# A change to a kernel

A Trainium2 kernel in raw Bass. Each change is traced through the code before it is run; then its result is given, and at the end why.

## The inputs

From the reference program:

~~~python
D_MODEL = 1024
BATCH = 1
SEQ = 512
DEPTH = 2
A_HEADS = 8
A_HEAD_DIM = 64
IDX_HEADS = 8
IDX_DIM = 64
TOPK_MAX = 256
B_HEADS = 8
Q_RANK = 256
KV_RANK = 128
NOPE_DIM = 64
ROPE_DIM = 32
V_DIM = 64
ROPE_THETA = 10000.0
NUM_BUCKETS = 32
MAX_DISTANCE = 128
D_FF = 2816
CONV_WIDTH = 3
Q_BLOCK = 128
LN_EPS = 1e-5
RMS_EPS = 1e-6
DEEPNORM_ALPHA = (2 * DEPTH) ** 0.25
DEEPNORM_BETA = (8 * DEPTH) ** -0.25
A_WIDTH = A_HEADS * A_HEAD_DIM
B_WIDTH = B_HEADS * V_DIM
SPLIT_SIZES = (A_WIDTH, A_WIDTH, A_WIDTH, IDX_HEADS * IDX_DIM, IDX_DIM, IDX_HEADS,
               Q_RANK, KV_RANK, ROPE_DIM, D_MODEL, D_MODEL)
IN_WIDTH = sum(SPLIT_SIZES)
CHUNK = 64
N_A_LAYERS = DEPTH // 2
N_B_LAYERS = DEPTH - N_A_LAYERS
RET_HEADS = 8
RET_QK_DIM = D_MODEL // RET_HEADS
RET_V_DIM = 2 * RET_QK_DIM
RET_QK_WIDTH = RET_HEADS * RET_QK_DIM
RET_WIDTH = RET_HEADS * RET_V_DIM
RET_IN_WIDTH = 2 * RET_QK_WIDTH + 2 * RET_WIDTH
DIFF_HEADS = 8
DIFF_V_DIM = 2 * DIFF_HEAD_DIM
EPS = 1e-6
def setup_inputs(seed=0):
    out = dict(first_inputs(seed))
    for name, value in second_inputs(seed + 1).items():
        if name != "x":
            out[name + "_2"] = value
    return out
def setup_inputs(seed=0):
    import zlib
    import numpy as np
    out = dict(_drawn_inputs(seed))
    spreads = {}
    factors = {'rel_bias': 8.0,
     'b_ada': 4.835,
     'q_norm_g': 8.0,
     'kv_norm_g': 8.0,
     'conv_b': 8.0,
     'kv_norm_2': 3.154,
     'lam_q2_2': 25.488,
     'lam_k2_2': 200.0,
     'sub_norm_b_2': 119.314,
     'lam_k1_2': 4.104}
    for name, (base, spread) in spreads.items():
        noise = np.random.default_rng([zlib.crc32(name.encode()), seed]).standard_normal(out[name].shape)
        drawn = base * np.exp(spread * noise) if base else spread * noise
        out[name] = jnp.asarray(drawn.astype(out[name].dtype))
    for name, factor in factors.items():
        out[name] = (out[name] * factor).astype(out[name].dtype)
    return out
~~~

## The kernel

This version passes the check below. Parts that the changes do not touch are left out, as marked.

~~~python
import math
from contextlib import ExitStack
import numpy as np
import concourse.bass as bass
from concourse import mybir
fp32 = mybir.dt.float32
fp32r = mybir.dt.float32r
bf16 = mybir.dt.bfloat16
i32 = mybir.dt.int32
ALU = mybir.AluOpType
ACT = mybir.ActivationFunctionType
P = 128
D = 1024
S = 512
DEPTH = 2
KD = D // P
NB = S // P
H = 8
HD = 64
# ... lines 20 to 25 left out
ALPHA = (2 * DEPTH) ** 0.25
# ... lines 27 to 29 left out
SLOT = 2048
GSLOT = 11 * P
KB = 1024
SLOT_IDX, SLOT_QK, SLOT_VA, SLOT_GATE, SLOT_UQ, SLOT_UKV, SLOT_BR, SLOT_OUT, SLOT_UP, SLOT_DOWN, SLOTS = (
    0, 4, 8, 10, 18, 19, 20, 24, 28, 50, 66)
TILE_IDX, TILE_QK, TILE_VA, TILE_GATE, TILE_UQ, TILE_UK, TILE_UV, TILE_BR, TILE_OUT, TILE_UP, TILE_DOWN, TILES = (
    0, 8, 16, 20, 36, 44, 48, 52, 68, 76, 120, 128)
HALVES = 9
SLOT2_Q, SLOT2_V, SLOT2_GATE, SLOT2_OUTA, SLOT2_K2, SLOT2_V2, SLOT2_Q2, SLOT2_G2, SLOT2_OUTB, SLOTS2 = (
    0, 8, 16, 24, 32, 36, 40, 44, 48, 52)
TILE2_Q, TILE2_V, TILE2_GATE, TILE2_OUTA, TILE2_K2, TILE2_V2, TILE2_Q2, TILE2_G2, TILE2_OUTB, TILES2 = (
    0, 16, 32, 48, 56, 64, 72, 80, 88, 96)
P_ADA, P_LN1G, P_LN1B, P_LN2G, P_LN2B, P_QN, P_KVN, P_CW, P_CB, P_IW, NP1 = (
    0, 48, 56, 64, 72, 80, 82, 83, 83 + 3 * 44, 83 + 4 * 44, 83 + 4 * 44 + 64)
Q_PRE, Q_POST, Q_KVN, Q_SUB, Q_LAM, NP2 = 0, 16, 32, 40, 41, 41 + 256
C_ID, C_ONE, C_MEAN, C_TRI, C_THR, C_INV, C_SGN, C_LNE, C_RMSE, C_SEL, NC = (
# ... lines 46 to 70 left out
    for at, half in ((D_RC, 64), (D_DC, 32)):
# ... lines 72 to 75 left out
    for at, half in ((D_SW1, 64), (D_SW2, 32)):
# ... lines 77 to 84 left out
def build(nc, a):
    ctx = ExitStack()
    with ctx:
        base = -(-nc.sbuf_base // 64) * 64
        def sb(name, shape, at, dt=fp32):
            return nc.alloc_sbuf_tensor_at(name, shape, dt, offset=base + int(at))
        def sem(name):
            return ctx.enter_context(nc.semaphore(name))
        x = sb("x", [P, KD, S], 0)
        w_raw = [sb(f"w_raw{i}", [P, SLOT], (16 + 8 * i) * KB) for i in range(2)]
        w_hi = [sb(f"w_hi{i}", [P, SLOT], (32 + 8 * i) * KB, fp32r) for i in range(2)]
        w_lo = [sb(f"w_lo{i}", [P, SLOT], (48 + 8 * i) * KB, fp32r) for i in range(2)]
        h_hi = sb("h_hi", [P, KD, S], 64 * KB, fp32r)
        h_lo = sb("h_lo", [P, KD, S], 80 * KB, fp32r)
        at = 96 * KB
        fixed = {}
        def keep(name, cols, dt=fp32):
            nonlocal at
            fixed[name] = sb(name, [P, cols], at, dt)
            at += -(-cols * 4 // 32) * 32
            return fixed[name]
# ... lines 106 to 108 left out
        par = [keep(f"par{i}", NP1) for i in range(DEPTH)]
        assert at - par_at >= 4 * S
        par2 = keep("par2", NP2)
        mod = [keep(f"mod{i}", 48) for i in range(DEPTH)]
        csilu = keep("csilu", 8)
        iw_tok = keep("iw_tok", 32)
        nmax = keep("nmax", 64)
        esum = keep("esum", 64)
# ... lines 117 to 122 stand in the diff
        ln_eps, rms_eps = ck[:, C_LNE:C_LNE + 1], ck[:, C_RMSE:C_RMSE + 1]
        gates = sb("gates", [P, 16, S], 109 * KB)
# ... lines 125 to 146 left out
        m_hi = sb("m_hi", [P, KD, S], 141 * KB, fp32r)
        m_lo = sb("m_lo", [P, KD, S], 157 * KB, fp32r)
# ... lines 149 to 152 left out
        cv = [sb(f"cv{i}", [P, S], 197 * KB + 2 * 2080 + 2048 * i) for i in range(2)]
        ytmp = [sb(f"ytmp{i}", [P, S], (88 + 2 * i) * KB) for i in range(2)]
# ... lines 155 to 160 stand in the diff
        step_m = [sb(f"step_m{i}", [P, S], (175 + i) * KB, bf16) for i in range(8)]
        wb = [sb(f"wb{i}", [P, 4, P], (183 + i) * KB, bf16) for i in range(3)]
# ... lines 163 to 199 left out
        banks = [ctx.enter_context(nc.psum_tensor(f"bank{i}", [P, 512], fp32)) for i in range(8)]
# ... lines 201 to 204 left out
        w_hi_done = sem("w_hi_done")
        w_ready = sem("w_ready")
        tile_done = sem("tile_done")
        tile_evac = sem("tile_evac")
# ... lines 209 to 213 left out
        ada_mod = sem("ada_mod")
# ... lines 215 to 223 left out
        h_hid = sem("h_hid")
        h_ready = sem("h_ready")
# ... lines 226 to 250 left out
        br_hi = sem("br_hi")
# ... lines 252 to 262 stand in the diff
        u_mul = sem("u_mul")
# ... lines 264 to 291 left out
        def tdone(l, t):
            return TILE_PRE + l * TILES + t + 1
        def slot_no(l, m):
            return l * SLOTS + m
        def hidx(l, which):
            return 2 * l + which
# ... lines 298 to 304 left out
        def _(sp):
# ... lines 306 to 326 left out
            def weights_loop(l, m, count, src, at):
                with sp.Fori(0, count // 2) as it:
                    for s in range(2):
                        sp.wait_ge(w_ready, it * 2 + (slot_no(l, m) + s - 1))
                        cols = src.shape[-1]
# ... lines 332 to 339 left out
            for l in range(DEPTH):
# ... lines 341 to 368 left out
                weights_loop(l, SLOT_BR, SLOT_DOWN - SLOT_BR, ws, SLOT_BR - 1)
                for f in range(KD + 1):
# ... lines 371 to 380 stand in the diff
            weights(2, 0, ws[0])
            weights(2, 1, ws[1])
            sp.wait_ge(std_done, 2 * DEPTH)
            sp.dma_start(rope[:, :], tab[:, D_RC:D_DC]).then_inc(tab_loaded, 16)
            sp.dma_start(mean_w, tab[:, D_SW1:D_SW2]).then_inc(tab_loaded, 16)
            sp.wait_ge(x_ready, KD * 2 * DEPTH)
# ... lines 387 to 394 left out
            sp.dma_start(mean_w, tab[:, D_SW2:D_BLK]).then_inc(tab_loaded, 16)
            sp.dma_start(causal, tab[:, D_BLK:D_DEC]).then_inc(tab_loaded, 16)
            weights_loop(2, SLOT2_OUTA, SLOTS2 - SLOT2_OUTA, ws, SLOT2_OUTA)
            for j in range(KD):
                sp.wait_ge(x_ready, (2 * DEPTH + 1) * KD + j + 1)
                sp.dma_start(a["out"][j], x[:, j, :]).then_inc(stored, 16)
# ... lines 401 to 406 stand in the diff
                        r = (first + s) % 2
# ... lines 408 to 424 stand in the diff
                pe.wait_ge(w_ready, slot_no(l, m) + 1)
            def wait_bank(l, t, nbanks=4):
                pe.wait_ge(tile_evac, tdone(l, t - nbanks))
            def mm3(out, w, cols, xh, xl, first, last):
                nc.tensor.matmul(out, w[0][:, cols], xh, start=first, stop=False)
                nc.tensor.matmul(out, w[0][:, cols], xl, start=False, stop=False)
                return nc.tensor.matmul(out, w[1][:, cols], xh, start=False, stop=last)
            def split(l, m):
                r = slot_no(l, m) % 2
                return w_hi[r], w_lo[r]
            def tile(out, w, at, xh, xl, ks, k0=0, first=True, last=True):
                for k in range(ks):
                    ins = mm3(out, w, slice(at + k * P, at + (k + 1) * P), xh[:, k0 + k, :], xl[:, k0 + k, :],
                              first and k == 0, last and k == ks - 1)
                return ins
            def tiles_loop(l, m, t, slots, after_slot=None):
                n = slot_no(l, m)
                with pe.Fori(0, slots // 2) as it:
                    for s in range(2):
                        pe.wait_ge(w_ready, it * 2 + (n + s + 1))
                        for q in range(2):
                            tt = t + 2 * s + q
                            pe.wait_ge(tile_evac, it * 4 + tdone(l, tt - 4))
                            tile(banks[tt % 4][:, :], split(l, m + s), q * D, h_hi, h_lo, KD).then_inc(tile_done, 1)
                        if after_slot:
                            after_slot(it, s)
            def ada_group(first, halves, late):
                pe.wait_ge(ada_used, 2 * (first + halves))
                for j in range(4 * halves):
                    ins = nc.tensor.matmul(banks[6][:, j:j + 1], ada_acc[late][:, j // 4, (j % 4) * P:(j % 4 + 1) * P],
                                           ones[:, 0:1], start=True, stop=True)
                ins.then_inc(ada_sum, 1)
# ... lines 457 to 473 left out
            def attention(l, kind):
# ... lines 475 to 479 left out
                for t in range(NU + 6):
# ... lines 481 to 512 left out
                    if t >= 5 and (t - 5) % H == H - 1:
# ... lines 514 to 519 left out
                                                      ident)
# ... lines 521 to 540 stand in the diff
                                  (h_hi[:, k, m * P:(m + 1) * P], h_lo[:, k, m * P:(m + 1) * P]), slice(0, P),
# ... lines 542 to 558 left out
                for half in range(2):
                    w = split(l, SLOT_VA + half)
                    wait_slot(l, SLOT_VA + half)
                    for m in range(NB):
                        if half == 0:
                            wait_bank(l, TILE_VA + m)
                        for k in range(4):
                            kk = 4 * half + k
                            ins = mm3(banks[m][:, :], (h_hi[:, kk, m * P:(m + 1) * P], h_lo[:, kk, m * P:(m + 1) * P]),
                                      slice(0, P), w[0][:, k * 512:(k + 1) * 512], w[1][:, k * 512:(k + 1) * 512],
                                      kk == 0, kk == KD - 1)
                        if half:
                            ins.then_inc(tile_done, 1)
# ... lines 572 to 585 stand in the diff
                pe.wait_ge(o_evac, NU * (aidx(l, 0) + 1))
                pe.wait_ge(yt_lo, NB * (aidx(l, 0) + 1))
                pe.wait_ge(c_done, 3 * (l + 1))
                w = split(l, SLOT_UQ)
                wait_slot(l, SLOT_UQ)
                for h in range(H):
                    wait_bank(l, TILE_UQ + h)
                    tile(banks[h % 4][:, :], w, h * 2 * P, c_hi, c_lo, 2).then_inc(tile_done, 1)
# ... lines 594 to 606 left out
                with pe.Fori(0, 2) as it:
                    for s in range(2):
                        pe.wait_ge(w_ready, it * 2 + (n + s + 1))
                        for q in range(2):
                            for branch in range(2):
                                b = 2 * q + branch
# ... lines 613 to 659 stand in the diff
                    pe.wait_ge(tile_evac, it * 4 + tdone(l, t + j))
                    pe.wait_ge(qk_ready, it * 4 + (swaps + j + 1))
                    nc.tensor.matmul(banks[4 + j % 2][:, :], matrix,
                                     dst[:, bass.ds(it * 4 + j, 1), :].rearrange("p o s -> p (o s)"),
# ... lines 664 to 820 left out
        def _(act):
# ... lines 822 to 827 left out
            def chain(ins):
                nonlocal n_act
                n_act += 1
                ins.then_inc(act_c, 1)
                act.wait_ge(act_c, n_act)
            def split_hi(l, m, cols=SLOT):
                n = slot_no(l, m)
                act.wait_ge(w_full[n % 2], 16 * (n // 2 + 1))
                A_(w_hi[n % 2][:, 0:cols], w_raw[n % 2][:, 0:cols], ACT.Copy).then_inc(w_hi_done, 1)
# ... lines 837 to 845 left out
            for i in range(NB):
                n = (i + 1) * P
                with act.Fori(0, 4) as it:
                    for half in range(2):
                        act.wait_ge(bias_mm, it * 2 + (i * 8 + half + 3))
                        act.wait_ge(bias_stored[half], it * 16 + 16 * (i * 4 + 1))
                        A_(stage[half][:, 0:n], banks[4 + half][:, 0:n], ACT.Copy).then_inc(bias_out, 1)
                        act.wait_ge(bias_out, it * 2 + (i * 8 + half + 3))
# ... lines 854 to 866 stand in the diff
            def softmax(l, kind):
                Ai = aidx(l, kind)
                for t in range(NU + 7):
# ... lines 870 to 875 left out
                    if 2 <= t <= NU + 1:
# ... lines 877 to 882 left out
                        A_(PT[u % 2][:, 0:n], banks[6 + u % 2][:, 0:n], ACT.Copy).then_inc(pt_evac, 1)
                    if t >= 6 and (t - 6) % H == H - 1:
                        i = (t - 6) // H
# ... lines 886 to 913 stand in the diff
                    if t < 4:
                        evac(l, t, iq[:, t, :]).then_inc(tile_evac, 1)
                    elif t == 4:
                        act.wait_ge(tile_done, tdone(l, t))
                        A_(ik2[0:64, :], banks[0][0:64, :], ACT.Copy)
                        act.wait_ge(kr_ready, l + 1)
                        A_(ik2[64:128, :], banks[0][0:64, :], ACT.Copy).then_inc(tile_evac, 1)
# ... lines 921 to 945 left out
                for t in range(8):
                    out, scale = (qa[:, t, :], HD ** -0.5) if t < 4 else (ka[:, t - 4, :], 1.0)
# ... lines 948 to 980 left out
                for f in range(KD):
                    act.wait_ge(m_ready, l * KD + f + 1)
                    for branch in range(2):
                        evac(l, TILE_BR + 2 * f + branch, br[2 * (f % 2) + branch][:, :]).then_inc(tile_evac, 1)
                    if f % 2:
                        split_hi(l, SLOT_BR + f // 2 + 2)
# ... lines 987 to 1002 stand in the diff
                        j0 = l * KF + s
                        act.wait_ge(conv, it * 8 + (4 * j0 + 4))
                        act.wait_ge(u_ready, it * 2 + (j0 + 1))
                        for c in range(2):
                            act.wait_ge(tile_done, it * 4 + tdone(l, t + c))
# ... lines 1008 to 1010 left out
                            A_(cv[c][:, :], banks[(t + c) % 4][:, :], ACT.Identity, bias=b, scale=w2
                               ).then_inc(tile_evac, 1)
# ... lines 1013 to 1016 left out
                        A_(u_hi[:, bass.ds(it * 2 + s, 1), :].rearrange("p o s -> p (o s)"), cv[0][:, :], ACT.Copy
                           ).then_inc(u_hid, 1)
                for f in range(KD):
# ... lines 1020 to 1034 stand in the diff
                A_(out[:, :], banks[4][:, :], ACT.Sqrt, bias=rms_eps, scale=1.0 / D).then_inc(std_done, 1)
            def take_h(which):
                for j in range(KD):
                    act.wait_ge(h_tmp, KD * which + j + 1)
                    A_(h_hi[:, j, :], ht[j % 2][:, :], ACT.Copy).then_inc(h_hid, 1)
# ... lines 1040 to 1047 left out
            def values_loop(m, t, groups, dst, half):
                with act.Fori(0, groups) as it:
                    act.wait_ge(half_done, it + (DEPTH * HALVES + half + 1))
                    split_hi_loop(it, 2, m + 2)
                    for b in range(NB):
                        act.wait_ge(tile_done, it * 4 + tdone(2, t + b))
                        A_(dst[:, b, bass.ds(it * 512, 512)], banks[b][:, :], ACT.Copy).then_inc(tile_evac, 1)
                    split_hi_loop(it, 2, m + 3)
            def gate_loop(m, t, slots, dst):
                with act.Fori(0, slots // 2) as it:
                    for q in range(4):
                        act.wait_ge(tile_done, it * 4 + tdone(2, t + q))
                        A_(dst[:, bass.ds(it * 4 + q, 1), :].rearrange("p o s -> p (o s)"), banks[q][:, :], ACT.Silu
# ... lines 1061 to 1068 stand in the diff
            act.wait_ge(qk_ready, 2 + 16)
            gate_loop(SLOT2_GATE, TILE2_GATE, 8, gr)
            for U in range(NB * H):
                act.wait_ge(r_var, U + 1)
                A_(bst[:, 32 + U % 2:33 + U % 2], bst[:, 16 + 2 * (U % 2) + 1:18 + 2 * (U % 2)], ACT.Sqrt, bias=rms_eps
# ... lines 1074 to 1079 left out
            A_(y_hi[:, 14:16, 3 * P:], yt[1][:, :, :], ACT.Copy).then_inc(ry_hi, 1)
            k0 = KD * (2 * DEPTH + 1)
            for f in range(KD):
                evac(2, TILE2_OUTA + f, y2[:, f, :], 2).then_inc(tile_evac, 1)
                split_hi(2, SLOT2_OUTA + f + 2)
                act.wait_ge(tile_evac, tdone(2, TILE2_OUTA + f))
# ... lines 1086 to 1092 stand in the diff
            values_loop(SLOT2_V2, TILE2_V2, 2, v2, 4)
            take_h(2)
# ... lines 1095 to 1133 left out
            k0 = KD * (2 * DEPTH + 3)
# ... lines 1135 to 1143 left out
        def _(dve):
# ... lines 1145 to 1150 left out
            def chain(ins):
                nonlocal n_dve
                n_dve += 1
                ins.then_inc(dve_c, 1)
                dve.wait_ge(dve_c, n_dve)
            def f32(ap):
                return ap.bitcast(fp32)
# ... lines 1158 to 1186 left out
            def ada_halves(number, count, late, part):
                with dve.Fori(0, count) as it:
                    acc = ada_acc[late][:, bass.ds(it + part, 1), :].rearrange("p o s -> p (o s)")
                    ring = (ada_early, ada_late)[late]
                    for s in range(2):
                        dve.wait_ge(ada_full[s], it * 16 + 16 * (number + 1))
                        for k in range(4):
                            c = csilu[:, 4 * s + k:4 * s + k + 1]
                            w = ring[s][:, k * 512:(k + 1) * 512]
                            if s == 0 and k == 0:
                                ins = V.tensor_scalar(acc, w, c, None, ALU.mult)
                            else:
                                ins = V.scalar_tensor_tensor(acc, w, c, acc, ALU.mult, ALU.add)
                            if k < 3:
                                ins.then_inc(ada_step, 1)
                                dve.wait_ge(ada_step, it * 6 + (number * 6 + 3 * s + k + 1))
                            else:
                                ins.then_inc(ada_used, 1)
                                dve.wait_ge(ada_used, it * 2 + (number * 2 + s + 1))
            def ada_take(l, group):
                dve.wait_ge(ada_sum, 2 * l + group + 1)
                cols = slice(16, 48) if group else slice(0, 16)
                chain(V.tensor_tensor(mod[l][:, cols], banks[6][:, 0:cols.stop - cols.start], par[l][:, cols], ALU.add))
                first = 32 if group else 8
                V.tensor_scalar(mod[l][:, first:first + 8], mod[l][:, first:first + 8], 1.0, None, ALU.add
                                ).then_inc(ada_mod, 1)
            for i in range(NB):
                n = (i + 1) * P
                with dve.Fori(0, 4) as it:
                    for half in range(2):
                        dve.wait_ge(bias_mm, it * 2 + (i * 8 + half + 1))
                        for g in range(4):
                            V.tensor_scalar(step_m[half * 4 + g][:, 0:n], posf[:, 0:n],
                                            qpos[:, bass.ds(it * 8 + (i * 32 + half * 4 + g), 1)], None, ALU.is_le
                                            ).then_inc(step_ready, 1)
                if i == 0:
                    dve.wait_ge(c_ready, 1)
# ... lines 1224 to 1234 stand in the diff
                U = Ai * NU + t
                n = (i + 1) * P
# ... lines 1237 to 1249 left out
            def softmax(l, kind):
                Ai = aidx(l, kind)
                for t in range(NU + 7):
# ... lines 1253 to 1265 left out
                    if t >= 6 and (t - 6) % H == H - 1:
                        i = (t - 6) // H
                        dve.wait_ge(yt_hi, Ai * NB + i + 1)
                        at = (slice(None), slice(4 * kind, 4 * kind + 4), slice(i * P, (i + 1) * P))
# ... lines 1270 to 1292 stand in the diff
                dve.wait_ge(tile_done, tdone(l, 4))
# ... lines 1294 to 1329 left out
                for i in range(1, NB):
                    n = (i + 1) * P
                    sc = sel[:, sel_at[i]:sel_at[i] + n]
# ... lines 1333 to 1351 left out
                for f in range(KD):
                    p, q = br[2 * (f % 2)], br[2 * (f % 2) + 1]
                    dve.wait_ge(tile_evac, tdone(l, TILE_BR + 2 * f))
                    V.tensor_tensor(p[:, :], p[:, :], gates[:, f, :], ALU.mult)
                    dve.wait_ge(tile_evac, tdone(l, TILE_BR + 2 * f + 1))
                    chain(V.tensor_tensor(q[:, :], q[:, :], gates[:, KD + f, :], ALU.mult))
                    V.tensor_tensor(p[:, :], p[:, :], q[:, :], ALU.add).then_inc(br_sum, 1)
                    dve.wait_ge(br_hi, l * KD + f + 1)
                    dve.wait_ge(br_sum, l * KD + f + 1)
# ... lines 1361 to 1368 stand in the diff
                    for s in range(2):
                        t = TILE_UP + 2 * s
# ... lines 1371 to 1386 left out
                        j = bass.ds(it * 2 + s, 1)
# ... lines 1388 to 1398 stand in the diff
                    dve.wait_ge(std_done, 2 * DEPTH + e + 1)
                    chain(V.reciprocal(rstd[:, :], rstd[:, :]))
                for j in range(KD + 1):
                    if j < KD:
                        dve.wait_ge(h_ready, KD * hidx(2, which) + j - 1)
# ... lines 1404 to 1445 left out
            def ret_gate(U):
                h, i = divmod(U, NB)
                at = (slice(None), slice(2 * h, 2 * h + 2), slice(i * P, (i + 1) * P))
# ... lines 1449 to 1453 left out
            def ret_lo(U):
                h, i = divmod(U, NB)
                at = (slice(None), slice(2 * h, 2 * h + 2), slice(i * P, (i + 1) * P))
# ... lines 1457 to 1575 left out
    stream, par, down, ukv, ada = [], [], [], [], []
# ... lines 1577 to 1579 left out
        at = np.cumsum([0, 512, 512, 512, 512, 64, 8, 256, 128, 32, 1024, 1024])
# ... lines 1581 to 1610 left out
        cols(sub_norm_b_2[0], 1), np.broadcast_to(lam, (P, 256))], axis=1)
    rel = np.asarray(rel_bias)
    before = np.concatenate([np.zeros((1, H), f), rel[:-1]])
# ... lines 1614 to 1633 left out
~~~

## The check

Each version is built for the chip and then run in the instruction-level simulator with its race detector on. The run must end, and the outputs must be finite and agree with the reference within bounds. A version can fail by a data race, a semaphore race, a deadlock, NaN or inf, wrong values, a read of memory that it has not written, or a refusal by the build. The simulator fills memory that was never written with NaN and refuses most reads of bytes that still belong to an earlier tile.

## Change 1, to the kernel above

~~~diff
--- before.py
+++ after.py
@@ -117,6 +117,7 @@
         rsum = keep("rsum", 64)
         top8 = keep("top8", 8)
         small = keep("small", 32)
+        ln_gb = keep("ln_gb", 16)
         assert at <= 109 * KB, at
         ident, ones, mean_w = ck[:, C_ID:C_ID + P], ck[:, C_ONE:C_ONE + P], ck[:, C_MEAN:C_MEAN + P]
         causal = ck[:, C_TRI:C_TRI + 512]
@@ -155,6 +156,10 @@
         ht = [sb(f"ht{i}", [P, S], (187 + 2 * i) * KB) for i in range(2)]
         sq = [sb(f"sq{i}", [P, S], (191 + 2 * i) * KB) for i in range(2)]
         rstd = sb("rstd", [P, S], 195 * KB)
+        ln_sq = [sb(f"ln_sq{i}", [P, S], (197 + 2 * i) * KB) for i in range(2)]
+        ln_shift = sb("ln_shift", [P, S], 201 * KB)
+        ln_rstd = sb("ln_rstd", [P, S], 203 * KB)
+        ln_mean = sb("ln_mean", [P, S], 205 * KB)
         ada_early = [sb(f"ada_early{i}", [P, SLOT], (109 + 8 * i) * KB) for i in range(2)]
         ada_late = [sb(f"ada_late{i}", [P, SLOT], (64 + 8 * i) * KB) for i in range(2)]
         ada_acc = [sb("ada_acc_early", [P, 8, 512], 125 * KB), sb("ada_acc_late", [P, 4, 512], 80 * KB)]
@@ -252,11 +257,17 @@
         m_ready = sem("m_ready")
         z_ready = sem("z_ready")
         mean_done = sem("mean_done")
+        shift_ready = sem("shift_ready")
         zc_ready = sem("zc_ready")
         sq_ready = sem("sq_ready")
         sq_used = sem("sq_used")
+        rest_done = sem("rest_done")
+        rest_ready = sem("rest_ready")
+        var_ready = sem("var_ready")
         std_done = sem("std_done")
+        zs_ready = sem("zs_ready")
         zn_ready = sem("zn_ready")
+        gb_ready = sem("gb_ready")
         x_ready = sem("x_ready")
         conv = sem("conv")
         silu = sem("silu")
@@ -371,10 +382,10 @@
                     if f < KD:
                         for s in range(2):
                             weights(l, SLOT_DOWN + 2 * f + s, a["w_down"][l, 2 * f + s])
-                    if l == 0 and 1 <= f <= 4:
-                        if f == 1:
+                    if l == 0 and f < 4:
+                        if f == 0:
                             sp.wait_ge(tile_done, tdone(0, TILE_DOWN - 1))
-                        for k in range(22 + 2 * f, 24 + 2 * f):
+                        for k in range(24 + 2 * f, 26 + 2 * f):
                             ada(k, ada_late)
             ws = a["w_stream2"]
             tab = a["consts2"]
@@ -401,6 +412,11 @@
             sp.wait_ge(stored, 16 * KD)
         @block.gpsimd
         def _(pool):
+            def lo(n, cols=SLOT):
+                r = n % 2
+                pool.wait_ge(w_hi_done, n + 1)
+                nc.gpsimd.tensor_tensor(w_lo[r][:, 0:cols], w_raw[r][:, 0:cols],
+                                        w_hi[r][:, 0:cols].bitcast(fp32), ALU.subtract).then_inc(w_ready, 1)
             def lo_loop(first, count, cols):
                 with pool.Fori(0, count // 2) as it:
                     for s in range(2):
@@ -408,17 +424,31 @@
                         pool.wait_ge(w_hi_done, it * 2 + (first + s + 1))
                         nc.gpsimd.tensor_tensor(w_lo[r][:, 0:cols], w_raw[r][:, 0:cols],
                                                 w_hi[r][:, 0:cols].bitcast(fp32), ALU.subtract).then_inc(w_ready, 1)
+            def norm_sub(l, which):
+                k = 2 * l + which
+                pool.wait_ge(rest_ready, k + 1)
+                pool.wait_ge(zc_ready, KD * (k + 1))
+                for f in range(2, KD):
+                    if f == KD - 1:
+                        pool.wait_ge(sq_ready, KD * (k + 1))
+                    nc.gpsimd.tensor_tensor(x[:, f, :], x[:, f, :], ln_mean[:, :], ALU.subtract).then_inc(zs_ready, 1)
+            lo(slot_no(0, 0))
+            lo(slot_no(0, 1))
             for l in range(DEPTH):
                 n = slot_no(l, 0)
-                lo_loop(n, SLOT_UQ, SLOT)
-                for m, cols in ((SLOT_UQ, SLOT), (SLOT_UKV, 1024)):
-                    r = (n + m) % 2
-                    pool.wait_ge(w_hi_done, n + m + 1)
-                    nc.gpsimd.tensor_tensor(w_lo[r][:, 0:cols], w_raw[r][:, 0:cols],
-                                            w_hi[r][:, 0:cols].bitcast(fp32), ALU.subtract).then_inc(w_ready, 1)
-                lo_loop(n + SLOT_BR, SLOT_DOWN - SLOT_BR, SLOT)
+                lo_loop(n + 2, SLOT_UQ - 2, SLOT)
+                lo(n + SLOT_UQ)
+                lo(n + SLOT_UKV, 1024)
+                lo_loop(n + SLOT_BR, SLOT_UP - SLOT_BR, SLOT)
+                lo(n + SLOT_UP)
+                norm_sub(l, 0)
+                lo(n + SLOT_UP + 1)
+                lo_loop(n + SLOT_UP + 2, SLOT_DOWN - SLOT_UP - 2, SLOT)
                 lo_loop(n + SLOT_DOWN, SLOTS - SLOT_DOWN, GSLOT)
-            lo_loop(slot_no(2, 0), SLOTS2, SLOT)
+                lo(n + SLOTS)
+                norm_sub(l, 1)
+                lo(n + SLOTS + 1)
+            lo_loop(slot_no(2, 2), SLOTS2 - 2, SLOT)
         @block.tensor
         def _(pe):
             def wait_slot(l, m):
@@ -521,20 +551,61 @@
                         ins.then_inc(yt_done, 1)
             def stat(w, bank, src, f, first=0):
                 return nc.tensor.matmul(banks[bank][:, :], w, src, start=(f == first), stop=(f == KD - 1))
-            def variance(l, which):
+            def norm_stats(l, which, f):
                 k = 2 * l + which
-                for f in range(KD):
-                    pe.wait_ge(sq_ready, k * KD + f + 1)
-                    stat(mean_w, 5, sq[f % 2][:, :], f).then_inc(sq_used, 1)
+                def first_mean(j):
+                    pe.wait_ge(z_ready, 4 * k + j + 1)
+                    ins = nc.tensor.matmul(banks[4][:, :], mean_w, x[:, j, :], start=(j == 0), stop=(j == 3))
+                    if j == 3:
+                        ins.then_inc(mean_done, 1)
+                def rest(j):
+                    pe.wait_ge(zc_ready, KD * k + j + 1)
+                    ins = nc.tensor.matmul(banks[5][:, :], mean_w, x[:, j, :], start=(j == 4), stop=(j == KD - 1))
+                    if j == KD - 1:
+                        ins.then_inc(rest_done, 1)
+                def square(j):
+                    pe.wait_ge(sq_ready, KD * k + j + 1)
+                    nc.tensor.matmul(banks[7][:, :], mean_w, ln_sq[j % 2][:, :], start=(j == 0), stop=(j == KD - 1)
+                                     ).then_inc(sq_used, 1)
+                if 1 <= f <= 4:
+                    first_mean(f - 1)
+                elif f == 5:
+                    square(0)
+                    square(1)
+                elif f == 6:
+                    square(2)
+                    square(3)
+                    rest(4)
+                    square(4)
+                elif f == 7:
+                    for j in range(5, KD):
+                        rest(j)
+                        square(j)
+            def slot_tiles(l, m, t):
+                wait_slot(l, m)
+                for q in range(2):
+                    wait_bank(l, t + q)
+                    tile(banks[(t + q) % 4][:, :], split(l, m), q * D, h_hi, h_lo, KD).then_inc(tile_done, 1)
+            def first_slot(l, m, t, xh, xl, ready, count, nbanks=4):
+                w = split(l, m)
+                wait_slot(l, m)
+                for q in range(2):
+                    wait_bank(l, t + q, nbanks)
+                for k in range(KD):
+                    pe.wait_ge(ready, count + k + 1)
+                    for q in range(2):
+                        ins = mm3(banks[q][:, :], w, slice(q * D + k * P, q * D + (k + 1) * P), xh[:, k, :], xl[:, k, :],
+                                  k == 0, k == KD - 1)
+                        if k == KD - 1:
+                            ins.then_inc(tile_done, 1)
             def wait_h(l, which):
                 pe.wait_ge(h_ready, KD * (hidx(l, which) + 1))
             for l in range(DEPTH):
-                wait_h(l, 0)
-                tiles_loop(l, SLOT_IDX, TILE_IDX, 4)
+                first_slot(l, SLOT_IDX, TILE_IDX, h_hi, h_lo, h_ready, KD * hidx(l, 0))
+                for m in range(1, 4):
+                    slot_tiles(l, SLOT_IDX + m, TILE_IDX + 2 * m)
                 pe.wait_ge(ada_mod, 2 * l + 1)
                 pe.wait_ge(iw_ready, 2 * l + 1)
-                if l:
-                    pe.wait_ge(zn_ready, KD * 2)
                 for m in range(NB):
                     for k in range(KD):
                         ins = mm3(banks[5][:, m * 8:m * 8 + 8],
@@ -572,14 +643,9 @@
                     if half == 0:
                         ins.then_inc(half_done, 1)
                 pe.wait_ge(c_stdd, 2 * (l + 1))
-                for m in range(2):
-                    wait_slot(l, SLOT_GATE + m)
-                    for q in range(2):
-                        t = TILE_GATE + 2 * m + q
-                        wait_bank(l, t)
-                        tile(banks[t % 4][:, :], split(l, SLOT_GATE + m), q * D, h_hi, h_lo, KD).then_inc(tile_done, 1)
-                    if m == 0:
-                        ada_group(12 * l + 4, 8, 0)
+                slot_tiles(l, SLOT_GATE, TILE_GATE)
+                ada_group(12 * l + 4, 8, 0)
+                slot_tiles(l, SLOT_GATE + 1, TILE_GATE + 2)
                 tiles_loop(l, SLOT_GATE + 2, TILE_GATE + 4, 6)
                 pe.wait_ge(ada_mod, 2 * l + 2)
                 attention(l, 0)
@@ -613,47 +679,32 @@
                                 pe.wait_ge(tile_evac, it * 8 + tdone(l, TILE_BR + 4 * s + b - 4))
                                 tile(banks[b][:, :], split(l, SLOT_BR + s), q * D + branch * 512, h_hi, h_lo, 4,
                                      4 * branch).then_inc(tile_done, 1)
-                pe.wait_ge(m_ready, 2 + KD * (l + 1))
-                for f in range(KD):
+                first_slot(l, SLOT_OUT, TILE_OUT, m_hi, m_lo, m_ready, 2 + KD * l, 2)
+                norm_stats(l, 0, 1)
+                for f in range(2, KD):
                     if f % 2 == 0:
                         wait_slot(l, SLOT_OUT + f // 2)
                     wait_bank(l, TILE_OUT + f, 2)
                     tile(banks[f % 2][:, :], split(l, SLOT_OUT + f // 2), (f % 2) * D, m_hi, m_lo, KD
                          ).then_inc(tile_done, 1)
-                    if f:
-                        pe.wait_ge(z_ready, KD * 2 * l + f)
-                        stat(mean_w, 4, x[:, f - 1, :], f - 1)
-                pe.wait_ge(z_ready, KD * (2 * l + 1))
-                stat(mean_w, 4, x[:, KD - 1, :], KD - 1).then_inc(mean_done, 1)
-                variance(l, 0)
-                wait_h(l, 1)
-                tiles_loop(l, SLOT_UP, TILE_UP, SLOT_DOWN - SLOT_UP)
-                pe.wait_ge(zn_ready, KD * (2 * l + 1))
-                def down(f, it=0):
+                    norm_stats(l, 0, f)
+                first_slot(l, SLOT_UP, TILE_UP, h_hi, h_lo, h_ready, KD * hidx(l, 1))
+                slot_tiles(l, SLOT_UP + 1, TILE_UP + 2)
+                tiles_loop(l, SLOT_UP + 2, TILE_UP + 4, SLOT_DOWN - SLOT_UP - 2)
+                def down(f):
                     for s in range(2):
                         if f == 0:
                             pe.wait_ge(u_ready, 1 + KF * l + 11 * (s + 1))
-                        pe.wait_ge(w_ready, it * 4 + slot_no(l, SLOT_DOWN + 2 * f + s) + 1)
+                        wait_slot(l, SLOT_DOWN + 2 * f + s)
                         if s == 0:
-                            pe.wait_ge(tile_evac, it * 2 + tdone(l, TILE_DOWN + f - 2))
+                            wait_bank(l, TILE_DOWN + f, 2)
                         ins = tile(banks[f % 2][:, :], split(l, SLOT_DOWN + s), 0, u_hi, u_lo, 11, 11 * s, s == 0, s == 1)
                         ins.then_inc(tile_done if s else half_done, 1)
-                down(0)
-                down(1)
-                pe.wait_ge(z_ready, KD * (2 * l + 1) + 1)
-                stat(mean_w, 4, x[:, 0, :], 0)
-                with pe.Fori(0, 3) as it:
-                    for q in range(2):
-                        down(2 + q, it)
-                        pe.wait_ge(z_ready, it * 2 + (KD * (2 * l + 1) + 2 + q))
-                        nc.tensor.matmul(banks[4][:, :], mean_w,
-                                         x[:, bass.ds(it * 2 + (1 + q), 1), :].rearrange("p o s -> p (o s)"),
-                                         start=False, stop=False)
-                if l == 0:
-                    ada_group(12, 4, 1)
-                pe.wait_ge(z_ready, KD * (2 * l + 2))
-                stat(mean_w, 4, x[:, KD - 1, :], KD - 1).then_inc(mean_done, 1)
-                variance(l, 1)
+                for f in range(KD):
+                    down(f)
+                    if l == 0 and f == 6:
+                        ada_group(12, 4, 1)
+                    norm_stats(l, 1, f)
             def swap_loop(l, m, t, slots, dst, swaps, matrix):
                 n = slot_no(l, m)
                 def swap(it, j):
@@ -854,13 +905,12 @@
                         act.dma_start(bias_dram[:, bass.ds(it * 32 + (i * P + half * 16), 16), 0:n],
                                       stage[half][:, 0:n]
                                       ).then_inc(bias_stored[half], 16)
-            def make_h(l, which, j):
-                k = KD * hidx(l, which) + j
+            def make_h(j):
                 if j >= 2:
-                    act.wait_ge(h_ready, k - 1)
-                sh, sc = mod[l][:, 24 * which + j:24 * which + j + 1], mod[l][:, 24 * which + 8 + j:24 * which + 9 + j]
-                A_(ht[j % 2][:, :], x[:, j, :], ACT.Identity, bias=sh, scale=sc)
-                A_(h_hi[:, j, :], x[:, j, :], ACT.Identity, bias=sh, scale=sc).then_inc(h_hid, 1)
+                    act.wait_ge(h_ready, j - 1)
+                how = dict(bias=mod[0][:, j:j + 1], scale=mod[0][:, 8 + j:9 + j])
+                A_(ht[j % 2][:, :], x[:, j, :], ACT.Identity, **how)
+                A_(h_hi[:, j, :], x[:, j, :], ACT.Identity, **how).then_inc(h_hid, 1)
             def evac(l, t, out, nb=4, **how):
                 act.wait_ge(tile_done, tdone(l, t))
                 return A_(out, banks[t % nb][:, :], how.pop("func", ACT.Copy), **how)
@@ -886,28 +936,59 @@
                         act.wait_ge(yt_done, Ai * NB + i + 1)
                         A_(h_hi[:, 4 * kind:4 * kind + 4, i * P:(i + 1) * P],
                            banks[2][:, :].rearrange("p (j q) -> p j q", j=4), ACT.Copy).then_inc(yt_hi, 1)
+            def norm_tile(l, which, t, f, split_after=None):
+                k = 2 * l + which
+                if 2 <= f < 6:
+                    act.wait_ge(z_ready, 4 * k + f - 1)
+                elif f >= 6:
+                    act.wait_ge(zc_ready, KD * k + f - 1)
+                gate = 16 + 24 * which + f
+                evac(l, t + f, ytmp[f % 2][:, :], 2, scale=mod[l][:, gate:gate + 1]).then_inc(tile_evac, 1)
+                if f == 4:
+                    act.wait_ge(mean_done, k + 1)
+                    A_(ln_shift[:, :], banks[4][:, :], ACT.Copy, scale=2.0).then_inc(shift_ready, 1)
+                if split_after and f < 7:
+                    split_hi(l, *split_after)
+                for j in ((), (), (), (), (0, 1), (2, 3), (4, 5, 6), (7,))[f]:
+                    act.wait_ge(zc_ready, KD * k + j + 1)
+                    if k * KD + j >= 2:
+                        act.wait_ge(sq_used, k * KD + j - 1)
+                    A_(ln_sq[j % 2][:, :], x[:, j, :], ACT.Square).then_inc(sq_ready, 1)
+                if split_after and f == 7:
+                    split_hi(l, *split_after)
             def norm_tail(l, which):
                 k = 2 * l + which
-                for f in range(KD):
-                    act.wait_ge(zc_ready, k * KD + f + 1)
-                    if k * KD + f >= 2:
-                        act.wait_ge(sq_used, k * KD + f - 1)
-                    A_(sq[f % 2][:, :], x[:, f, :], ACT.Square).then_inc(sq_ready, 1)
-                act.wait_ge(sq_used, (k + 1) * KD)
-                A_(rstd[:, :], banks[5][:, :], ACT.Sqrt, bias=ln_eps).then_inc(std_done, 1)
+                act.wait_ge(var_ready, k + 1)
+                A_(ln_rstd[:, :], ln_rstd[:, :], ACT.Sqrt, bias=ln_eps).then_inc(std_done, 1)
                 g, b = (P_LN1G, P_LN1B) if which == 0 else (P_LN2G, P_LN2B)
+                last = k == 2 * DEPTH - 1
+                if not last:
+                    act.wait_ge(gb_ready, k + 1)
+                    for j in range(KD):
+                        act.wait_ge(zn_ready, k * KD + j + 1)
+                        if j >= 2:
+                            act.wait_ge(h_ready, KD * (k + 1) + j - 1)
+                        how = dict(bias=ln_gb[:, 8 + j:9 + j], scale=ln_gb[:, j:j + 1])
+                        A_(ht[j % 2][:, :], x[:, j, :], ACT.Identity, **how)
+                        A_(h_hi[:, j, :], x[:, j, :], ACT.Identity, **how).then_inc(h_hid, 1)
+                    act.wait_ge(h_hid, KD * (k + 2))
                 for f in range(KD):
                     act.wait_ge(zn_ready, k * KD + f + 1)
                     A_(x[:, f, :], x[:, f, :], ACT.Identity, bias=par[l][:, b + f:b + f + 1],
                        scale=par[l][:, g + f:g + f + 1]).then_inc(x_ready, 1)
+                    if last:
+                        rms_square(0, f, x, sq)
+            def rms_square(e, f, src, dst):
+                if e in (0, 2):
+                    act.wait_ge(x_ready, KD * (2 * DEPTH - 1 + e // 2) + f + 1)
+                act.wait_ge(sq_used, KD * (2 * DEPTH + e) + f - 1)
+                A_(dst[f % 2][:, :], src[:, f, :], ACT.Square).then_inc(sq_ready, 1)
             act.wait_ge(x_loaded, 16)
             for l in range(DEPTH):
-                if l:
-                    act.wait_ge(x_ready, KD * 2 * l)
-                act.wait_ge(ada_mod, 2 * l + 1)
-                for j in range(KD):
-                    make_h(l, 0, j)
                 if l == 0:
+                    act.wait_ge(ada_mod, 1)
+                    for j in range(KD):
+                        make_h(j)
                     split_hi(0, 0)
                     split_hi(0, 1)
                 for t in range(8):
@@ -987,16 +1068,8 @@
                     act.wait_ge(br_sum, l * KD + f + 1)
                     A_(m_hi[:, f, :], br[2 * (f % 2)][:, :], ACT.Copy).then_inc(br_hi, 1)
                 for f in range(KD):
-                    if f >= 2 or l:
-                        act.wait_ge(z_ready, 2 * l * KD + f - 1)
-                    evac(l, TILE_OUT + f, ytmp[f % 2][:, :], 2, scale=mod[l][:, 16 + f:17 + f]).then_inc(tile_evac, 1)
-                    if f % 2:
-                        split_hi(l, SLOT_OUT + f // 2 + 2)
+                    norm_tile(l, 0, TILE_OUT, f, (SLOT_OUT + f // 2 + 2,) if f % 2 else None)
                 norm_tail(l, 0)
-                act.wait_ge(x_ready, KD * (2 * l + 1))
-                act.wait_ge(ada_mod, 2 * l + 2)
-                for j in range(KD):
-                    make_h(l, 1, j)
                 with act.Fori(0, KF // 2) as it:
                     for s in range(2):
                         t = TILE_UP + 2 * s
@@ -1020,15 +1093,11 @@
                     act.wait_ge(half_done, HALVES * l + 2 + f)
                     cols = GSLOT if f < KD - 1 else SLOT
                     split_hi(l, SLOT_DOWN + 2 * f + 2, cols)
-                    act.wait_ge(z_ready, KD * (2 * l + 1) + f - 1)
-                    evac(l, TILE_DOWN + f, ytmp[f % 2][:, :], 2, scale=mod[l][:, 40 + f:41 + f]).then_inc(tile_evac, 1)
-                    split_hi(l, SLOT_DOWN + 2 * f + 3, cols)
+                    norm_tile(l, 1, TILE_DOWN, f, (SLOT_DOWN + 2 * f + 3, cols))
                 norm_tail(l, 1)
             def rms_squares(e, src, dst, out):
-                k0 = KD * (2 * DEPTH + e)
                 for f in range(KD):
-                    act.wait_ge(sq_used, k0 + f - 1)
-                    A_(dst[f % 2][:, :], src[:, f, :], ACT.Square).then_inc(sq_ready, 1)
+                    rms_square(e, f, src, dst)
                 rms_root(e, out)
             def rms_root(e, out):
                 act.wait_ge(sq_used, KD * (2 * DEPTH + e + 1))
@@ -1061,8 +1130,7 @@
                            ).then_inc(tile_evac, 1)
                         if q % 2:
                             split_hi_loop(it, 2, m + q // 2 + 2)
-            act.wait_ge(x_ready, KD * 2 * DEPTH)
-            rms_squares(0, x, sq, rstd)
+            rms_root(0, rstd)
             take_h(0)
             raw_loop(SLOT2_Q, TILE2_Q, 8, qk[:, :, :, :].rearrange("p h w s -> p (h w) s"))
             values_loop(SLOT2_V, TILE2_V, 4, vr, 0)
@@ -1086,7 +1154,6 @@
                 act.wait_ge(sq_used, k0 + f - 1)
                 A_(sqp[f % 2][:, :], y2[:, f, :], ACT.Square).then_inc(sq_ready, 1)
             rms_root(1, rstdp)
-            act.wait_ge(x_ready, KD * (2 * DEPTH + 1))
             rms_squares(2, x, sq, rstd)
             take_h(1)
             raw_loop(SLOT2_K2, TILE2_K2, 4, k2)
@@ -1224,11 +1291,9 @@
                 ada_halves(i, 1, 0, i)
             dve.wait_ge(rope_ready, 1)
             chain(V.tensor_scalar(rope[64:128, S:2 * S], rope[64:128, S:2 * S], ck[64:128, C_SGN:C_SGN + 1], None, ALU.mult))
-            def lo_h(l, which):
-                for j in range(KD):
-                    k = KD * hidx(l, which) + j
-                    dve.wait_ge(h_hid, k + 1)
-                    V.tensor_tensor(h_lo[:, j, :], ht[j % 2][:, :], f32(h_hi[:, j, :]), ALU.subtract).then_inc(h_ready, 1)
+            def lo_h(n, j):
+                dve.wait_ge(h_hid, KD * n + j + 1)
+                V.tensor_tensor(h_lo[:, j, :], ht[j % 2][:, :], f32(h_hi[:, j, :]), ALU.subtract).then_inc(h_ready, 1)
             def logits(l, kind, t):
                 Ai = aidx(l, kind)
                 i, h = units[t]
@@ -1270,23 +1335,55 @@
                         V.tensor_tensor(h_lo[at], banks[2][:, :].rearrange("p (j q) -> p j q", j=4), f32(h_hi[at]),
                                         ALU.subtract).then_inc(yt_lo, 1)
             def residual(l, which, t, f):
+                k = 2 * l + which
+                if f == 4:
+                    dve.wait_ge(shift_ready, k + 1)
+                    dve.wait_ge(z_ready, 4 * (k + 1))
+                    for j in range(4):
+                        V.tensor_tensor(x[:, j, :], x[:, j, :], ln_shift[:, :], ALU.subtract).then_inc(zc_ready, 1)
+                    for j in range(4, KD):
+                        ins = V.scalar_tensor_tensor(x[:, j, :], x[:, j, :], ALPHA, ln_shift[:, :], ALU.mult, ALU.subtract)
+                    chain(ins)
                 dve.wait_ge(tile_evac, tdone(l, t + f))
-                V.scalar_tensor_tensor(x[:, f, :], x[:, f, :], ALPHA, ytmp[f % 2][:, :], ALU.mult, ALU.add
-                                       ).then_inc(z_ready, 1)
+                if f < 4:
+                    V.scalar_tensor_tensor(x[:, f, :], x[:, f, :], ALPHA, ytmp[f % 2][:, :], ALU.mult, ALU.add
+                                           ).then_inc(z_ready, 1)
+                else:
+                    V.tensor_tensor(x[:, f, :], x[:, f, :], ytmp[f % 2][:, :], ALU.add).then_inc(zc_ready, 1)
+            def affine(l, which):
+                k = 2 * l + which
+                g, b = (P_LN1G, P_LN1B) if which == 0 else (P_LN2G, P_LN2B)
+                m, at = (mod[l], 24) if which == 0 else (mod[l + 1], 0)
+                dve.wait_ge(ada_mod, k + 2)
+                V.tensor_tensor(ln_gb[:, 0:8], par[l][:, g:g + 8], m[:, at + 8:at + 16], ALU.mult)
+                chain(V.tensor_tensor(ln_gb[:, 8:16], par[l][:, b:b + 8], m[:, at + 8:at + 16], ALU.mult))
+                V.tensor_tensor(ln_gb[:, 8:16], ln_gb[:, 8:16], m[:, at:at + 8], ALU.add).then_inc(gb_ready, 1)
             def norm_tail(l, which):
                 k = 2 * l + which
-                dve.wait_ge(mean_done, k + 1)
-                dve.wait_ge(z_ready, (k + 1) * KD)
-                for f in range(KD):
-                    V.tensor_tensor(x[:, f, :], x[:, f, :], banks[4][:, :], ALU.subtract).then_inc(zc_ready, 1)
+                dve.wait_ge(rest_done, k + 1)
+                V.tensor_copy(ln_mean[:, :], banks[5][:, :]).then_inc(rest_ready, 1)
+                dve.wait_ge(rest_ready, k + 1)
+                chain(V.tensor_tensor(ln_rstd[:, :], ln_mean[:, :], ln_mean[:, :], ALU.mult))
+                dve.wait_ge(sq_used, KD * (k + 1))
+                V.tensor_tensor(ln_rstd[:, :], banks[7][:, :], ln_rstd[:, :], ALU.subtract).then_inc(var_ready, 1)
+                dve.wait_ge(zc_ready, KD * (k + 1))
+                for f in range(2):
+                    ins = V.tensor_tensor(x[:, f, :], x[:, f, :], ln_mean[:, :], ALU.subtract)
+                chain(ins)
                 dve.wait_ge(std_done, k + 1)
-                chain(V.reciprocal(rstd[:, :], rstd[:, :]))
-                dve.wait_ge(zc_ready, (k + 1) * KD)
-                for f in range(KD):
-                    V.tensor_tensor(x[:, f, :], x[:, f, :], rstd[:, :], ALU.mult).then_inc(zn_ready, 1)
+                chain(V.reciprocal(ln_rstd[:, :], ln_rstd[:, :]))
+                last = k == 2 * DEPTH - 1
+                for f in range(KD + 1):
+                    if f < KD:
+                        if f >= 2:
+                            dve.wait_ge(zs_ready, 6 * k + f - 1)
+                        V.tensor_tensor(x[:, f, :], x[:, f, :], ln_rstd[:, :], ALU.mult).then_inc(zn_ready, 1)
+                    if f and not last:
+                        lo_h(k + 1, f - 1)
             ada_take(0, 0)
+            for j in range(KD):
+                lo_h(0, j)
             for l in range(DEPTH):
-                lo_h(l, 0)
                 ada_halves(12 * l + 4, 2, 0, 0)
                 chain(V.tensor_copy(iw_hi[:, :], par[l][:, P_IW:P_IW + 64]))
                 V.tensor_tensor(iw_lo[:, :], par[l][:, P_IW:P_IW + 64], f32(iw_hi[:, :]), ALU.subtract).then_inc(iw_ready, 1)
@@ -1361,8 +1458,9 @@
                     V.tensor_tensor(m_lo[:, f, :], p[:, :], f32(m_hi[:, f, :]), ALU.subtract).then_inc(m_ready, 1)
                 for f in range(KD):
                     residual(l, 0, TILE_OUT, f)
+                    if f == 4:
+                        affine(l, 0)
                 norm_tail(l, 0)
-                lo_h(l, 1)
                 V.memset(up[0][:, 0:2], 0.0)
                 chain(V.memset(up[1][:, 0:2], 0.0))
                 with dve.Fori(0, KF // 2) as it:
@@ -1388,11 +1486,12 @@
                         V.tensor_tensor(u_lo[:, j, :].rearrange("p o s -> p (o s)"), cv[0][:, :],
                                         f32(u_hi[:, j, :].rearrange("p o s -> p (o s)")), ALU.subtract).then_inc(u_ready, 1)
                 for f in range(KD):
-                    if l == 0 and 2 <= f <= 5:
-                        ada_halves(10 + f, 1, 1, f - 2)
+                    if l == 0 and f < 4:
+                        ada_halves(12 + f, 1, 1, f)
+                    if l == 0 and f == KD - 1:
+                        ada_take(1, 0)
+                        affine(0, 1)
                     residual(l, 1, TILE_DOWN, f)
-                if l == 0:
-                    ada_take(1, 0)
                 norm_tail(l, 1)
             def rms_h(which, gain, e):
                 if e is not None:
~~~

### Trace

1. Diff in order.
 - `ln_gb`: 64 bytes in the kept area.
 - `ln_sq` at 197 and 199 KB, `ln_shift` 201, `ln_rstd` 203, `ln_mean` 205.
 - Semaphores `shift_ready`, `rest_done`, `rest_ready`, `var_ready`, `zs_ready`, `gb_ready`.
 - SP: late ada loads one `f` earlier.
 - Pool: `lo`, `norm_sub`, slots regrouped.
 - PE: `norm_stats` on banks 4, 5, 7; `first_slot`, `slot_tiles`; `down` unrolled; waits on `zn_ready` removed.
 - ACT: `make_h` only at the start, `norm_tile`, new `norm_tail`, `rms_square`.
 - DVE: split `residual`, `affine`, interleaved `lo_h`.

2. Space. `par` is 2 x 1312, `par2` 1216, `mod` 384, and the small ones with `ln_gb` come to 1152, so 5376 of 13312 bytes. The lines that keep `ck` and the rest are left out, so the total cannot be formed; growth is 64 bytes. The new tiles end at 207 KB above `base`, under about 208 KB usable; `sbuf_base` is not printed.

3. Overlap at 197 to 207 KB. `cv` ends at 197 KB + 4160 + 4096 = 205 KB + 64 bytes, so it touches all but `ln_sq`, including the head of `ln_mean`. Can an UP-loop write to `cv` meet a Pool read of `ln_mean`? DVE waits `zs_ready` up to 6k+6 before its last `zn_ready`, and ACT waits all `zn_ready` before the UP loop. Ordered. In the other direction, ACT writes `ln_shift` at f=4 after `mean_done`, which follows `z_ready` from DVE, itself after the last `cv` read.

4. Statistics. `mean_w` over four tiles gives half the mean of 512 features, and `scale=2.0` restores it. After the shift the first four tiles sum to zero, so bank 5 over j=4..7 is the remaining mean. Bank 7 minus its square is the variance. `V.tensor_tensor(ln_rstd, banks[7], ln_rstd)` has one PSUM input, which is legal. Pool touches only SBUF.

5. Counts. `z_ready` rises 4 per norm: k=0 gives 1..4, k=3 ends at 16. `zc_ready` rises 4 at the shift and 4 at f=4..7. `zs_ready` rises 6. DVE at f=2 waits 6k+1 and at f=7 waits 6k+6, matching Pool's tiles 2 and 7.

6. `residual` at f=4: `dve.wait_ge(z_ready, 4 * (k + 1))` closes the read of tile 3 just written, and `chain(ins)` closes the scaling of tiles 4..7 before the add. PE's mean reads of tiles 0..3 ended before `shift_ready`.

7. Does Pool overwrite x while ACT still squares it? Pool waits `rest_ready`, which needs `rest_done` from `rest(7)`. PE order at f=7 is rest 5, square 5, rest 6, square 6, rest 7; `square(6)` waited `sq_ready` for tile 6. Tiles 2..6 are therefore squared. For tile 7 Pool adds `sq_ready, KD*(k+1)`. DVE's tiles 0 and 1 follow `sq_used, KD*(k+1)`. Closed.

8. Cycle hunt in the down phase. ACT f=4 splits DOWN+10, evacuates, waits `mean_done` (PE after `down(4)`, z_ready 4k+4), then splits DOWN+11 before its squares. `down(5)` thus needs no square. ACT f=5 squares 2 and 3 need squares 0 and 1 used; PE does them after `down(5)`. ACT f=6, tile 6 needs `sq_used` for square 4, done at PE f=6 after `rest(4)`; `zc_ready` for tile 6 comes from DVE f=6 after this same `tile_evac`. ACT f=7 waits for square 5, after `down(7)`, whose slots 14 and 15 were split at f=6 ahead of the squares. No cycle.

9. Weights. `lo(n+SLOT_UP)` precedes `norm_sub(l, 0)`; slot UP is split at ACT f=5 and UP+1 at f=7. `first_slot` needs only UP. Loop counts 16, 8, 20, 16, 50 are even. Slots 132 and 133 are made by `lo(n + SLOTS)` and `+1` at l=1, so the last loop rightly starts at `slot_no(2, 2)`. Slot 28 overwrites 26 after tiles 4, 5; slot 29 overwrites 27 after tile 7.

10. `first_slot` banks. For UP, `wait_bank` with 4 asks only for tile 72, whereas bank 0 last held tile 74. Is that a race? The first matmul also waits for `h_ready` at 8*hidx+1, which DVE raises after `residual` of all eight tiles, hence after both evacuations. For OUT, nbanks=2 asks for tiles 66 and 67, covering banks 0 and 1. `m_ready` keeps its offset: 2 + KD*l + k + 1 ends at the old 2 + KD*(l+1).

11. Removed waits. The `zn_ready` guard at l=1 protected bank 5; now DVE reads banks 5 and 7 before any new `h_ready`, so PE's later writes are ordered. Removed `x_ready` before h: h now reads normalised x, and the affine of x follows on ACT. DVE's next x access waits on a later ACT `tile_evac`. ACT is strict FIFO by the Trainium skill's TensorE page on queues, and that evacuation also lies behind many further cross-engine exchanges.

12. `affine`: ((z*g+b)*sc+sh) equals z*(g*sc) + (b*sc+sh). `ada_mod` waits are 2, 3, 4 for k=0, 1, 2; `ada_take(1, 0)` supplies 3 just before `affine(0, 1)`. `gb_ready` reaches 3, with three waits. Reuse of `ln_gb` follows `lo_h`, which waited `h_hid`.

13. Ada timing. Loads 24..31 match `ada_halves(12..15)`. SP waits for tile TILE_DOWN-1, so h_hi and the head of h_lo are free. The accumulator ends at 88 KB, where `ytmp` begins. `ada_group(12, 4, 1)` waits `ada_used` 32, reached at DVE f=3. PE issues it at f=6 and DVE takes it at f=7: no cycle. SP at f=1 waits for DVE's half 12, which needs only loads 24 and 25.

14. h production. ACT at j waits `h_ready` 8(k+1)+j-1; DVE does tile 1's multiply, then `lo_h` 0, and so on, so both advance. `ht` at 187 KB lies under the likely tail of `u_lo`; it is written only after `var_ready`, after all down tiles. `ytmp` inside h_lo is consumed before `lo_h`.

15. The last norm: `rms_square(0, f, x, sq)` waits `x_ready` 24+f+1 and `sq_used` 32+f-1. From f=2 PE must already be doing RMS sums. PE's wait there is left out; if it waited for all of `x_ready`, ACT would stall. Nothing printed shows such a wait. `variance` is removed, and any other call would be in left-out lines; RMS reads bank 4 while `variance` wrote bank 5, so a call there would not fit. SP's overwrite of `mean_w` waits `std_done` 4, after the last square.

16. Weighing: no printed line gives a failure. The riskiest new access is Pool's in-place subtraction on x beside ACT's squares, closed by the placing of `rest(7)` after `square(6)` and by the `sq_ready` wait for tile 7. Remaining doubts are unseen: PE's RMS prologue and the kept-area total. The forecast is that the version should pass.

Verdict before the run: it passes the check (chance of passing: 80 in 100).

### Result

The version passed the check.

## Why change 1 passed

A near version failed with a data race:

~~~text
RaceCondition: Single-core race (core 0)
WRITE(x_49) without proper synchronization with prior op READ(x_49) which is Activation instruction #386, but this WRITE is only synchronized with Activation instructions through #385.
Prior Instruction I-10316 : ACT Activation wait:S[sq_used]>=6 out=[dt.float32@ln_sq1_121_set:[[512, 128], [1, 512]]] in=[dt.float32@x_49_set+3584:[[4096, 128], [1, 512]], 0, 1, 0] func=ActivationFunctionType.Square  update:S[sq_ready]++1
[cut]
~~~

From that version to this one:

~~~diff
--- before.py
+++ after.py
@@ -430,4 +430,6 @@
                 pool.wait_ge(zc_ready, KD * (k + 1))
                 for f in range(2, KD):
+                    if f == KD - 1:
+                        pool.wait_ge(sq_ready, KD * (k + 1))
                     nc.gpsimd.tensor_tensor(x[:, f, :], x[:, f, :], ln_mean[:, :], ALU.subtract).then_inc(zs_ready, 1)
             lo(slot_no(0, 0))
@@ -979,5 +981,5 @@
             def rms_square(e, f, src, dst):
                 if e in (0, 2):
-                    act.wait_ge(x_ready, KD * (2 * DEPTH + e // 2) + f + 1 - (KD if e == 0 else 0))
+                    act.wait_ge(x_ready, KD * (2 * DEPTH - 1 + e // 2) + f + 1)
                 act.wait_ge(sq_used, KD * (2 * DEPTH + e) + f - 1)
                 A_(dst[f % 2][:, :], src[:, f, :], ACT.Square).then_inc(sq_ready, 1)
~~~

The tightest place is Pool's `norm_sub`, which rewrites x tiles 2 to 7 while ACT may still be squaring them. Pool's first wait, `rest_ready`, follows `rest_done`, which PE raises on `rest(7)`. PE issues `square(6)` before it, and that waits `sq_ready` for tile 6, so the squares of tiles 2 to 6 have finished. Nothing on that path covers tile 7: its square needs only `zc_ready` and `sq_used`, and PE consumes it after `rest(7)`.

The line `pool.wait_ge(sq_ready, KD * (k + 1))`, taken at `f == KD - 1`, closes this case. The near version lacks it. Its message names a Square that reads x at `+3584`, which is 7 x 512, so tile 7. Its wait, `sq_used>=6`, is k*KD + j - 1 for k = 0 and j = 7. The racing write was ordered through Activation #385 and not #386. The printed part does not name the writer; Pool's subtraction of tile 7 is the likely one, since it is what the added wait holds back.

The deciding rule comes from the code and the message: an in-place write needs a wait that covers each earlier read by another engine. The skill agrees that engines run in parallel and synchronize only through semaphores. Behaviour on a chip was not run.

The trace in hindsight. The forecast was right. Step 7 decided it: it found that `rest(7)` covers squares only through tile 6 and that the `sq_ready` wait covers tile 7, which is what the near run shows. Recounting gives the same values: 5376 kept bytes, `cv` ending at 205 KB + 64, `ada_used` 32, and slots 132 and 133.

Steps 2 and 15 left the kept-area total and PE's RMS prologue open because their lines are left out. The pass settles both for the build and the simulator. Step 14 guessed the place of `u_lo`, and step 13 took SP's wait on DVE's half 12 from an unprinted helper. Step 15 checked `rms_square` only for `e = 0`. The second hunk of the repair changes nothing there, but for `e = 2` it lowers the waits on `x_ready` from 41..48 to 33..40. The old line, `act.wait_ge(x_ready, KD * (2 * DEPTH + 1))`, asked for 40 at that place, and SP takes 41..48 as the sign of the final output, so the near version seems to hold a second fault, a wait that could not be met. The printed message does not report it, and this hunk has no part in the race on tile 7.

To carry over. When an in-place update moves to another engine beside readers of the same tiles, trace for each tile, the last above all, which wait proves that tile's read complete; a completion signal on a different chain may stop one tile short.
